# A change to a kernel

A Trainium2 kernel in Tile. Each change is traced through the code before it is run; then its result is given, and at the end why.

## The inputs

From the reference program:

~~~python
D_MODEL = 1024
BATCH = 1
SEQ = 512
DEPTH = 2
HEAD_DIM = 64
CONV_CH = 256
CONV_K = 31
SC_CH = 256
SC_K = 3
SWA_Q_HEADS = 4
SWA_KV_HEADS = 2
WINDOW = 128
BLOCK = 128
FOX_HEADS = 4
N_BUCKETS = 32
MAX_DISTANCE = 128
D_FF = 2816
N_BRANCH = 4
EPS = 1e-6
NEG_INF = -1e30
SWA_COLS = (SWA_Q_HEADS + 2 * SWA_KV_HEADS) * HEAD_DIM
FOX_COLS = 3 * FOX_HEADS * HEAD_DIM + FOX_HEADS
_SIZES = (CONV_CH, CONV_CH,
          SC_CH, SC_CH, SC_CH,
          SWA_Q_HEADS * HEAD_DIM, SWA_KV_HEADS * HEAD_DIM, SWA_KV_HEADS * HEAD_DIM,
          FOX_HEADS * HEAD_DIM, FOX_HEADS * HEAD_DIM, FOX_HEADS * HEAD_DIM, FOX_HEADS,
          N_BRANCH * D_MODEL)
SPLITS = tuple(int(s) for s in np.cumsum(_SIZES)[:-1])
IN_COLS = int(sum(_SIZES))
kernel_name = "hybrid_gated_conformer_shortconv_swa_fox"
_drawn_inputs = setup_inputs
def setup_inputs(seed: int = 0) -> dict:
    key = jax.random.key(seed)
    ks = jax.random.split(key, 32)
    L, D = DEPTH, D_MODEL
    return {
        "x": _normal(ks[0], (BATCH, SEQ, D), 1.0),
        "rel_bias": _normal(ks[1], (N_BUCKETS, SWA_Q_HEADS), 0.5),
        "ffn1_norm": 1.0 + _normal(ks[2], (L, D), 0.05),
        "ffn1_w_gate": _normal(ks[3], (L, D, D_FF), D ** -0.5),
        "ffn1_w_up": _normal(ks[4], (L, D, D_FF), D ** -0.5),
        "ffn1_w_down": _normal(ks[5], (L, D_FF, D), D_FF ** -0.5),
        "mix_norm": 1.0 + _normal(ks[6], (L, D), 0.05),
        "w_in": _normal(ks[7], (L, D, IN_COLS), D ** -0.5),
        "b_forget": 3.0 + _normal(ks[8], (L, FOX_HEADS), 0.5),
        "conf_dw": _normal(ks[9], (L, CONV_K, CONV_CH), CONV_K ** -0.5),
        "conf_dw_b": _normal(ks[10], (L, CONV_CH), 0.02),
        "conf_ln_g": 1.0 + _normal(ks[11], (L, CONV_CH), 0.05),
        "conf_ln_b": _normal(ks[12], (L, CONV_CH), 0.02),
        "conf_w_out": _normal(ks[13], (L, CONV_CH, D), CONV_CH ** -0.5),
        "sc_conv": _normal(ks[14], (L, SC_K, SC_CH), SC_K ** -0.5),
        "sc_w_out": _normal(ks[15], (L, SC_CH, D), SC_CH ** -0.5),
        "swa_q_norm": 1.0 + _normal(ks[16], (L, HEAD_DIM), 0.05),
        "swa_k_norm": 1.0 + _normal(ks[17], (L, HEAD_DIM), 0.05),
        "swa_sink": _normal(ks[18], (L, SWA_Q_HEADS), 0.5),
        "swa_w_o": _normal(ks[19], (L, SWA_Q_HEADS * HEAD_DIM, D), (SWA_Q_HEADS * HEAD_DIM) ** -0.5),
        "fox_q_norm": 1.0 + _normal(ks[20], (L, HEAD_DIM), 0.05),
        "fox_k_norm": 1.0 + _normal(ks[21], (L, HEAD_DIM), 0.05),
        "fox_w_o": _normal(ks[22], (L, FOX_HEADS * HEAD_DIM, D), (FOX_HEADS * HEAD_DIM) ** -0.5),
        "w_out": _normal(ks[23], (L, D, D), D ** -0.5),
        "ffn2_norm": 1.0 + _normal(ks[24], (L, D), 0.05),
        "ffn2_w_gate": _normal(ks[25], (L, D, D_FF), D ** -0.5),
        "ffn2_w_up": _normal(ks[26], (L, D, D_FF), D ** -0.5),
        "ffn2_w_down": _normal(ks[27], (L, D_FF, D), D_FF ** -0.5),
    }
def setup_inputs(seed=0):
    import zlib
    import numpy as np
    out = dict(_drawn_inputs(seed))
    spreads = {}
    factors = {'conf_dw_b': 3.4,
     'conf_ln_b': 7.088,
     'swa_q_norm': 8.0,
     'swa_k_norm': 8.0,
     'swa_sink': 29.626,
     'fox_q_norm': 6.609,
     'fox_k_norm': 5.872}
    for name, (base, spread) in spreads.items():
        noise = np.random.default_rng([zlib.crc32(name.encode()), seed]).standard_normal(out[name].shape)
        drawn = base * np.exp(spread * noise) if base else spread * noise
        out[name] = __import__('jax').numpy.asarray(drawn.astype(out[name].dtype))
    for name, factor in factors.items():
        out[name] = (out[name] * factor).astype(out[name].dtype)
    return out
~~~

## The kernel

This version passes the check below. Parts that the changes do not touch are left out, as marked.

~~~python
from collections import deque
from contextlib import ExitStack
import numpy as np
import concourse.bass as bass
from concourse import mybir
F32 = mybir.dt.float32
F32R = mybir.dt.float32r
BF16 = mybir.dt.bfloat16
I32 = mybir.dt.int32
AF = mybir.ActivationFunctionType
ALU = mybir.AluOpType
AX = mybir.AxisListType
P = 128
S = 512
NB = 4
D = 1024
# ... lines 17 to 23 stand in the diff
O_DW = 24
O_DWB = O_DW + 62
O_LNG = O_DWB + 2
O_LNB = O_LNG + 2
O_SC = O_LNB + 2
O_AQ = O_SC + 6
O_AK, O_FQ, O_FK = O_AQ + 1, O_AQ + 2, O_AQ + 3
O_SK = O_AK + 3
O_BF = O_SK + 4
NPAR = O_BF + 4
C_ONE = 0
C_ID = 128
# ... lines 36 to 38 left out
C_OH = 641
C_NEG = C_OH + 384
NCST = C_NEG + 384
SWA_PAIRS = ((0, 2), (1, 3))
NMM = 4
ZORDER = ("ca0", "cb0", "ca1", "cb1", "sc0", "A", "sx0", "sb0", "V", "sc1", "F", "sx1", "sb1")
GROUPS = {"A": 384, "V": 388, "F": 512}
NMM = 4
def _trunk(tc, xin, wst, wa, wv, wf, par, relb, cst, out):
    nc = tc.nc
    ctx = ExitStack()
    odd = ctx.enter_context(tc.tile_pool(name="odd", bufs=1))
# ... lines 51 to 60 stand in the diff
    def PSB():
        uid[0] += 1
        return psp.tile([P, S], F32, tag="bg", bufs=8 - NMM, name=f"bg_{uid[0]}")
    def TP():
        return T([P, S], F32, "tp", 4)
    def SP():
        return T([P, S], F32, "sp", 3)
# ... lines 68 to 74 stand in the diff
    def step(g):
        try:
            next(g)
            return True
        except StopIteration:
            return False
    def spawn(g):
        if step(g):
            active.append(g)
    def tick(start=0, nsmall=0):
        active[:] = [g for g in list(active) if step(g)]
        for _ in range(start):
            if waiting:
                spawn(waiting.popleft())
        for _ in range(nsmall):
            if small:
                small.popleft()()
    V, A = nc.vector, nc.scalar
    mm = nc.tensor.matmul
    unit = [None]
    after_unit = mybir.DependencyInfo(mybir.DependencyClass.Sync, mybir.DependencyReason.DATA)
    def stt(o, i0, s, i1, a, b):
        return V.scalar_tensor_tensor(out=o, in0=i0, scalar=s, in1=i1, op0=a, op1=b)
    def ts(o, i0, s1, s2, a, b=None):
        if b is None:
            V.tensor_scalar(out=o, in0=i0, scalar1=s1, scalar2=None, op0=a)
        else:
            V.tensor_scalar(out=o, in0=i0, scalar1=s1, scalar2=s2, op0=a, op1=b)
    x = [T([P, S], F32, f"x{k}") for k in range(KD)]
    pt_ = T([P, 2 * NPAR], F32, "par")
    ct = T([P, C_OH], F32, "cst")
    nc.sync.dma_start(pt_, par)
    ones = ct[:, C_ONE:C_ONE + P]
    one = ct[:, C_1:C_1 + 1]
    ident = ct[:, C_ID:C_ID + P]
    tri = ct[:, C_TRI:C_TRI + 2 * P]
    def pc(l, o, n=1):
# ... lines 112 to 151 stand in the diff
            for i in range(2):
                nc.sync.dma_start(ts_[i][0][:, sl], wst[i, :, sl])
            for k in (1, 2, 3) if h == 0 else (4, 5, 6, 7):
                nc.sync.dma_start(x[k], xin[:, k, :])
        nc.sync.dma_start(ct, cst[:, 0:C_OH])
        norm_split(st, 0)
        for h in range(2):
            sl = slice(512 * h, 512 * h + 512)
            for t in ts_:
# ... lines 161 to 172 stand in the diff
        mm(ps, lhsT=w[0], rhs=xx[0], start=first, stop=False)
        mm(ps, lhsT=w[0], rhs=xx[1], start=False, stop=False)
        unit[0] = mm(ps, lhsT=w[1], rhs=xx[0], start=False, stop=last)
    def split(o_hi, o_lo, src):
        A.copy(o_hi, src)
        V.tensor_sub(o_lo, src, f(o_hi))
    def rsq(v, n):
        r, t = SM(n), SM(n)
        ri = r.bitcast(I32)
        ts(ri, v.bitcast(I32), 1, None, ALU.logical_shift_right)
        ts(ri, ri, -1, 0x5F3759DF, ALU.mult, ALU.add)
        for _ in range(3):
            stt(t, r, -0.5, r, ALU.mult, ALU.mult)
            V.tensor_mul(t, t, v)
            stt(r, t, 1.5, r, ALU.add, ALU.mult)
        return r
    def row_factor(src, scale, eps, res):
        ps = PSB()
        for j in range(NB):
            mm(ps[:, j:j + 1], lhsT=src[:, j * P:(j + 1) * P], rhs=one, start=True, stop=True)
        v = SM(NB)
        ts(v, ps[:, 0:NB], scale, eps, ALU.mult, ALU.add)
        r = rsq(v, NB)
        yield
        ps = PSB()
        for j in range(NB):
            nc.tensor.transpose(ps[:, j * P:(j + 1) * P], r[:, j:j + 1].to_broadcast([P, P]), ident)
        A.copy(res, ps)
    class Norm:
        pass
    def norm_begin(l, off):
        st = Norm()
# ... lines 205 to 214 stand in the diff
        norm_sq(st, k)
    def norm_sq(st, k):
        if st.ss is None:
            st.ss = LT(24, F32)
            A.activation(st.ss, x[k], AF.Square)
        else:
            sq = TP()
            A.activation(sq, x[k], AF.Square)
            V.tensor_add(st.ss, st.ss, sq)
    def norm_end(st):
        st.rb = LT(28, F32)
        yield
        yield from row_factor(st.ss, 1.0 / D, EPS, st.rb)
    def renorm(st):
# ... lines 229 to 236 stand in the diff
    def proj(st, w, ps):
        for k in range(KD):
            mm3(ps, (w[0][:, k, :], w[1][:, k, :]), st.x[k], k == 0, k == KD - 1)
    def proj2(st, wa, pa, wb, pb):
        for k in range(KD):
            for w, ps in ((wa, pa), (wb, pb)):
                mm3(ps, (w[0][:, k, :], w[1][:, k, :]), st.x[k], k == 0, k == KD - 1)
            if k in (4, 6):
                tick()
    def down(hs, mg, nk, after):
        pss = [PSM() for _ in range(4)]
        for kc in range(nk):
            w = kt(nextw(), S)
            for c in range(4):
                for kk in range(2):
                    mm3(pss[c], (w[0][:, kk, c * P:(c + 1) * P], w[1][:, kk, c * P:(c + 1) * P]),
                        hs[2 * kc + kk], kc == 0 and kk == 0, kc == nk - 1 and kk == 1)
# ... lines 254 to 284 stand in the diff
                    norm_split(nxt, d)
                if last and fin is not None:
                    fin(d)
            for mg in range(2):
# ... lines 289 to 294 stand in the diff
    def setup():
        V.tensor_copy(idb, ident)
        V.tensor_copy(cmb, ct[:, C_CM:C_CM + P])
        rt = T([32, 4], F32, "rt")
        nc.gpsimd.dma_start(rt, relb)
        oh = TP()
        nc.gpsimd.dma_start(oh[0:32, 0:384], cst[0:32, C_OH:C_OH + 384])
        ng = TP()
        nc.gpsimd.dma_start(ng[0:4, 0:384], cst[0:4, C_NEG:C_NEG + 384])
        yield
        yield
        ps = PSB()
        mm(ps[0:4, 0:384], lhsT=rt, rhs=oh[0:32, 0:384], start=True, stop=True)
        br = TP()
        V.tensor_add(br[0:4, 0:384], ps[0:4, 0:384], ng[0:4, 0:384])
        scr = tc.dram_tile([4, P * 385], F32, name="toep")
        dst = bass.AP(tensor=scr.tensor, offset=scr.offset, ap=[[P * 385, 4], [385, P], [1, 384]])
        nc.gpsimd.dma_start(dst, br[0:4, 0:384].rearrange("p (o c) -> p o c", o=1).to_broadcast([4, P, 384]))
# ... lines 313 to 325 stand in the diff
                    tc.add_manual_dep(i.ins, unit[0].ins.name, after_unit, reason="paced")
            return go
        def glu(c, pa, pb):
            sg, ca = TP(), TP()
            V.tensor_mul(ca, pa, st.rb)
            if c == 0:
                V.tensor_mul(sg, pb, st.rb)
# ... lines 333 to 339 stand in the diff
            small.extend(conv_tap(c, j) for j in range(31))
            if c == 1:
                small.append(lambda: spawn(layernorm()))
        confT = []
        def layernorm():
            q0, q1, r = SP(), SP(), SP()
            V.tensor_add(q0, cacc[0], cacc[1])
            yield
            ps = PSB()
            mm(ps, lhsT=ones, rhs=q0, start=True, stop=True)
            for c in range(2):
                stt(cacc[c], ps, -4.0, cacc[c], ALU.mult, ALU.add)
            A.activation(q0, cacc[0], AF.Square)
            A.activation(q1, cacc[1], AF.Square)
# ... lines 354 to 356 left out
            for c in range(2):
                y, sg = TP(), TP()
                V.tensor_mul(y, cacc[c], r)
                ts(y, y, pc(l, O_LNG + c), pc(l, O_LNB + c), ALU.mult, ALU.add)
                A.activation(sg, y, AF.Sigmoid)
                V.tensor_mul(y, y, sg)
                hi, lo = LT(20 + 2 * c), LT(21 + 2 * c)
                split(hi, lo, y)
                confT.append((hi, lo))
                yield
        def qk_rsq(pv, nq, n):
            v = T([P, NB, n], F32, f"v{n}")
            for j in range(NB):
                sq = TP()
                A.activation(sq[:, 0:64 * n], pv[j][:, 0:64 * n], AF.Square)
                V.tensor_reduce(v[:, j, :], sq[:, 0:64 * n].rearrange("p (h c) -> p h c", c=64), AX.X, ALU.add)
            ts(v[:, :, 0:nq], v[:, :, 0:nq], 1.0, 64 * EPS, ALU.mult, ALU.add)
            ts(v[:, :, nq:n], v[:, :, nq:n], 1.0 / 64, EPS, ALU.mult, ALU.add)
            r = rsq(v.rearrange("p j h -> p (j h)"), NB * n)
            return r.rearrange("p (j h o) -> p j h o", j=NB, o=1)
        def qk_put(ps, g, hi, lo, done):
            A.activation(hi, ps, AF.Identity, scale=g)
            stt(lo, ps, g, f(hi), ALU.mult, ALU.subtract)
            done.append((hi, lo))
        cum = {}
        def forget():
            z = fl.rearrange("p j h -> p (j h)")
            ab, e, w, t = SM(16), SM(16), SM(16), SM(16)
            ts(ab, z, -1.0, None, ALU.mult)
            V.tensor_tensor(out=ab, in0=ab, in1=z, op=ALU.min)
            A.activation(e, ab, AF.Exp)
            ts(w, e, 1.0, None, ALU.add)
            A.activation(t, w, AF.Ln)
            stt(e, w, -1.0, e, ALU.add, ALU.subtract)
# ... lines 391 to 393 left out
            stt(t, z, 0.0, t, ALU.min, ALU.subtract)
            cq, ck = T([P, NB, 4, 2], F32, "cq"), T([P, NB, 4, 2], F32, "ck")
# ... lines 396 to 400 left out
            ps = PSB()
            mm(ps[:, 0:16], lhsT=tri[:, 0:P], rhs=t, start=True, stop=False)
            for j in range(1, NB):
                mm(ps[:, 4 * j:16], lhsT=tri[:, P:2 * P], rhs=t[:, 0:16 - 4 * j], start=False, stop=j == NB - 1)
            c = ps[:, 0:16].rearrange("p (j h o) -> p j h o", j=NB, o=1)
            V.tensor_copy(cq[:, :, :, 0:1], c)
            ts(ck[:, :, :, 1:2], c, -1.0, None, ALU.mult)
            cum["q"], cum["k"] = cq, ck
        fo = [(None, None), (None, None)]
        ptile = {}
        def fox_unit(h, i):
                W = (i + 1) * P
                N = max(W, 256)
                qs_ = slice(i * P, (i + 1) * P)
                ps = PSB()
                (qh, ql), (kh, kl) = qf[h], qf[4 + h]
                mm(ps[:, 0:N], lhsT=qh[:, qs_], rhs=kh[:, 0:N], start=True, stop=False)
                mm(ps[:, qs_], lhsT=idb, rhs=cmb, start=False, stop=False)
                mm(ps[:, 0:N], lhsT=qh[:, qs_], rhs=kl[:, 0:N], start=False, stop=False)
                mm(ps[:, 0:N], lhsT=ql[:, qs_], rhs=kh[:, 0:N], start=False, stop=True)
                nm, sm = SM(1), SM(1)
                V.tensor_reduce(nm, ps[:, 0:W], AX.X, ALU.max, negate=True)
                p = SP()
                A.activation(p[:, 0:W], ps[:, 0:W], AF.Exp, bias=nm, accum_out=sm)
                V.reciprocal(sm, sm)
# ... lines 426 to 433 stand in the diff
                for j in range(i + 1):
                    nc.tensor.transpose(pT[:, j * P:(j + 1) * P], p[:, j * P:(j + 1) * P], ident)
                split(ptile["h"][:, i, 0:i + 1, :].rearrange("p j c -> p (j c)"),
                      ptile["l"][:, i, 0:i + 1, :].rearrange("p j c -> p (j c)"), pT[:, 0:W])
        def fox_out(h):
                yield
                t, r = h // 2, slice(64 * (h % 2), 64 * (h % 2) + 64)
                if h % 2 == 0:
                    fo[t] = (LT(16 + 2 * t), LT(17 + 2 * t))
                ps = PSB()
                for j in range(NB):
                    q0 = min(j, 2)
                    v0, v1 = (z[:, j, P + t * P:P + (t + 1) * P] for z in (vh, vl))
                    p0, p1 = ptile["h"][:, q0:, j, :], ptile["l"][:, q0:, j, :]
                    o = ps[:, q0 * P:]
                    mm(o, lhsT=v0, rhs=p0, start=j == 0, stop=False)
                    mm(o, lhsT=v0, rhs=p1, start=False, stop=False)
                    mm(o, lhsT=v1, rhs=p0, start=False, stop=j == NB - 1)
                split(fo[t][0][r, :], fo[t][1][r, :], ps[r, :])
        qa = []
        so = [(None, None), (None, None)]
        stile = {}
        nsk = SM(4)
        ts(nsk, pc(l, O_SK, 4), -1.0, None, ALU.mult)
        def swa_unit(pr, n):
                W = P if n == 0 else 256
                nb = W // P
                qs_ = slice(n * P, (n + 1) * P)
                c0 = max(n - 1, 0) * P
                (qh, ql), (kh, kl) = qa[pr], qa[2]
                s = SP().rearrange("p (h k) -> p h k", h=2)
                for hf in range(2):
                    r = slice(64 * hf, 64 * hf + 64)
                    ps = PSB()
                    mm3(ps[:, 0:256], (qh[r, qs_], ql[r, qs_]), (kh[r, c0:c0 + 256], kl[r, c0:c0 + 256]),
                        True, True)
                    V.tensor_add(s[:, hf, 0:W], ps[:, 0:W], bias[:, 2 * pr + hf, 256 - W:256])
                mx, es, sm = SM(2), SM(2), SM(2)
                V.tensor_reduce(mx, s[:, :, 0:W], AX.X, ALU.max, negate=True)
                V.tensor_tensor(out=mx, in0=mx, in1=nsk[:, 2 * pr:2 * pr + 2], op=ALU.min)
                for hf in range(2):
                    h1 = slice(hf, hf + 1)
                    A.activation(es[:, h1], pc(l, O_SK + 2 * pr + hf), AF.Exp, bias=mx[:, h1])
                    A.activation(s[:, hf, 0:W], s[:, hf, 0:W], AF.Exp, bias=mx[:, h1], accum_out=sm[:, h1])
                V.tensor_add(sm, sm, es)
                V.reciprocal(sm, sm)
                for hf in range(2):
                    A.activation(s[:, hf, 0:W], s[:, hf, 0:W], AF.Identity, scale=sm[:, hf:hf + 1])
# ... lines 482 to 489 stand in the diff
                for hf in range(2):
                    for b in range(nb):
                        nc.tensor.transpose(pT[:, hf * W + b * P:hf * W + (b + 1) * P],
                                            s[:, hf, b * P:(b + 1) * P], ident)
                sl = (slice(0, 1), slice(1, 3), slice(3, 5), slice(5, 8, 2))[n]
                split(stile["h"][:, :, sl, :], stile["l"][:, :, sl, :],
                      pT[:, 0:2 * W].rearrange("p (h b c) -> p h b c", h=2, b=nb))
        def swa_out(pr):
                yield
                yield
                so[pr] = (LT(26 + 2 * pr), LT(27 + 2 * pr))
                for hf in range(2):
                    r = slice(64 * hf, 64 * hf + 64)
                    ps = PSB()
                    for n_, j in enumerate((0, 2, 1, 3)):
                        q0 = min(j, 2) * P
                        v0, v1 = vh[:, j, 0:P], vl[:, j, 0:P]
                        p0 = stile["h"][:, hf, 2 * j:2 * j + 2, :]
                        p1 = stile["l"][:, hf, 2 * j:2 * j + 2, :]
                        o = ps[:, q0:q0 + 256]
                        mm(o, lhsT=v0, rhs=p0, start=n_ == 0, stop=False, skip_group_check=True)
                        mm(o, lhsT=v0, rhs=p1, start=False, stop=False, skip_group_check=True)
                        mm(o, lhsT=v1, rhs=p0, start=False, stop=n_ >= 2, skip_group_check=True)
                    split(so[pr][0][r, :], so[pr][1][r, :], ps[r, :])
# ... lines 514 to 520 stand in the diff
            pv = [PSM() for _ in range(NB)]
            for kc in range(4):
                w = kt(nextw(), n)
                for j in range(NB):
                    sl = slice(j * P, (j + 1) * P)
                    for kk in range(2):
                        xh, xl = st.x[2 * kc + kk]
                        mm3(pv[j][:, 0:n], (xh[:, sl], xl[:, sl]), (w[0][:, kk, :], w[1][:, kk, :]),
                            kc == 0 and kk == 0, kc == 3 and kk == 1)
                if kc < 3:
                    tick(1, 1)
            if z == "V":
                for j in range(NB):
                    split(vh[:, j, :], vl[:, j, :], pv[j][:, 0:384])
                    V.tensor_add(fl[:, j, :], pv[j][:, 384:388], pc(l, O_BF, 4))
                spawn(forget())
            elif z == "A":
# ... lines 538 to 540 left out
            tick(1, 1)
        def qk_a(pv):
            zs = [LT(4 + j, F32) for j in range(NB)]
            for j in range(NB):
                A.copy(zs[j][:, 0:384], pv[j][:, 0:384])
            r = qk_rsq(pv, 4, 6)
            for j in range(NB):
                z = zs[j][:, 0:384].rearrange("p (h c) -> p h c", c=64)
                V.tensor_mul(z, z, r[:, j].to_broadcast([P, 6, 64]))
            for _ in range(4):
                yield
            for t, o in enumerate((O_AQ, O_AQ, O_AK)):
                yield
                ps = PSB()
                for j in range(NB):
                    nc.tensor.transpose(ps[:, j * P:(j + 1) * P], zs[j][:, t * P:(t + 1) * P], ident)
                qk_put(ps, pc(l, o), LT(16 + 2 * t), LT(17 + 2 * t), qa)
            for pr in range(2):
                waiting.extend(swa_unit(pr, n) for n in range(NB))
                waiting.append(swa_out(pr))
        def qk_f(pv):
            zs = [[LT(j, F32)[:, 0:264].rearrange("p (h c) -> p h c", c=66),
                   LT(4 + j, F32)[:, 0:264].rearrange("p (h c) -> p h c", c=66)] for j in range(NB)]
            for j in range(NB):
                for s_ in range(2):
                    A.copy(zs[j][s_][:, :, 0:64], pv[j][:, 256 * s_:256 * s_ + 256].rearrange("p (h c) -> p h c", c=64))
            r = qk_rsq(pv, 4, 8)
            for j in range(NB):
# ... lines 569 to 571 left out
            for _ in range(4):
                yield
            for j in range(NB):
                V.tensor_copy(zs[j][0][:, :, 64:66], cum["q"][:, j])
                V.tensor_copy(zs[j][1][:, :, 64:66], cum["k"][:, j])
            for t in range(8):
                if t % 2 == 0:
                    yield
                ps = PSB()
                for j in range(NB):
                    nc.tensor.transpose(ps[0:66, j * P:(j + 1) * P], zs[j][t // 4][:, t % 4, :], ident)
                b = 8 + 2 * t if t < 4 else 22 + 2 * t
                qk_put(ps[0:66, :], pc(l, (O_FQ, O_FK)[t // 4])[0:66], LT(b)[0:66, :], LT(b + 1)[0:66, :], qf)
            for h in range(4):
                waiting.extend(fox_unit(h, i) for i in range(NB))
                waiting.append(fox_out(h))
        def evacuate(z, ps):
            c = int(z[-1])
            if z in ("ca0", "ca1"):
                zp[z] = ps
# ... lines 592 to 598 stand in the diff
            elif z in ("sx0", "sx1"):
                su = zp["su"]
                V.tensor_mul(su[:, 2:2 + S], su[:, 2:2 + S], ps)
            else:
                su, t = zp["su"], TP()
                A.activation(t, su[:, 0:S], AF.Identity, scale=pc(l, O_SC + 3 * c))
                for j in (1, 2):
                    stt(t, su[:, j:j + S], pc(l, O_SC + 3 * c + j), t, ALU.mult, ALU.add)
                V.tensor_mul(t, t, ps)
                hi, lo = LT(22 + 2 * c), LT(23 + 2 * c)
                split(hi, lo, t)
                scT.append((hi, lo))
        wa, wb = kt(nextw()), kt(nextw())
        pa, pb_ = PSM(), PSM()
# ... lines 613 to 615 left out
        for z in ZORDER[2:]:
            if z in GROUPS:
                group(z)
                continue
            w, ps = kt(nextw()), PSM()
# ... lines 621 to 624 left out
            tick(1, 1)
# ... lines 626 to 628 left out
        def branch(ops, kind, rates):
            for mg in range(2):
                wo = kt(nextw(), S)
                for c in range(4):
                    d = 4 * mg + c
                    w, pg, pp = kt(nextw()), PSM(), PSM()
                    proj(st, w, pg)
# ... lines 636 to 638 left out
                    sg = TP()
                    A.activation(sg, pg, AF.Tanh, scale=0.5)
                    if kind == 0:
                        mg_[d] = LT(d, F32)
                        stt(mg_[d], sg, 1.0, pp, ALU.add, ALU.mult)
                    else:
                        stt(sg, sg, 1.0, pp, ALU.add, ALU.mult)
                        V.tensor_add(mg_[d], mg_[d], sg)
                    if kind == 3:
                        hi, lo = LT(mslots[d]), LT(mslots[d] + 1)
                        split(hi, lo, mg_[d])
                        mT.append((hi, lo))
                    tick(*rates)
        branch(scT, 0, (2, 2))
        branch(so, 1, (2, 3))
        while waiting:
            tick(2)
        branch(fo, 2, (0, 4))
        while active:
            tick(0, 9)
        branch(confT, 3, (0, 0))
        def after(d, ps):
            stt(x[d], ps, 0.5, x[d], ALU.mult, ALU.add)
            norm_split(nxt, d)
# ... lines 663 to 668 stand in the diff
    ps = PSB()
    for _ in range(13):
        mm(ps, lhsT=warm[:, 0:P], rhs=warm, start=True, stop=True)
    st = norm_begin(0, O_N1)
    load_first()
    for l in range(2):
        sm_ = norm_begin(l, O_NM)
        ffn(st, sm_, first=l == 0)
        s2 = norm_begin(l, O_N2)
        mixer(l, sm_, s2)
        if l == 0:
            st = norm_begin(1, O_N1)
            ffn(s2, st)
        else:
            ffn(s2, None, lambda d: nc.sync.dma_start(out[:, d, :], x[d]))
    ctx.close()
def _buckets():
    d = np.arange(P)
    big = 16 + (np.log(np.maximum(d, 1).astype(np.float32) / np.float32(16))
                / np.float32(np.log(8.0)) * np.float32(16)).astype(np.int32)
    return np.where(d < 16, d, np.minimum(big, 31))
def _constants():
    c = np.zeros((P, NCST), np.float32)
    p = np.arange(P)
    c[:, C_ONE:C_ONE + P] = 1.0 / D
    c[:, C_ID:C_ID + P] = np.eye(P)
    c[:, C_TRI:C_TRI + P] = p[:, None] <= p[None]
    c[:, C_TRI + P:C_TRI + 2 * P] = 1.0
    c[:, C_CM:C_CM + P] = np.where(p[None] <= p[:, None], 0.0, NEG)
# ... lines 698 to 701 left out
        if 0 <= dist < P:
            c[b[dist], C_OH + e] = 1.0
        else:
            c[:, C_NEG + e] = NEG
    return c
def _tiles_k8(w):
    n = w.shape[1] // P
    return w.reshape(KD, P, n, P).transpose(2, 1, 0, 3).reshape(n, P, 1024)
def _tiles_k2(w):
    kc = w.shape[0] // 256
    return w.reshape(kc, 2, P, 2, S).transpose(3, 0, 2, 1, 4).reshape(2, kc, P, 1024)
# ... lines 713 to 723 stand in the diff
    rep = lambda a: np.broadcast_to(a[None], (P, a.shape[0]))
    col = lambda a: np.tile(a, 2)[:, None]
    one = lambda a: np.concatenate([a, np.ones_like(a)])[:, None]
    for l in range(2):
        w = i["w_in"][l]
        ffn(l, 1)
        sl = lambda a, n=P: np.arange(a, a + n)
        cols = {"V": np.concatenate([sl(1664), sl(2304, 256), sl(2560, 4)]), "F": sl(1792, 512),
                "A": np.concatenate([sl(1280 + 64 * h, 64) for p in SWA_PAIRS for h in p] + [sl(1536)])}
        for c in range(2):
            for z, o in (("ca", 0), ("cb", 256), ("sb", 512), ("sc", 768), ("sx", 1024)):
                cols[f"{z}{c}"] = sl(o + P * c)
        chunks.extend(_tiles_k8(w[:, np.concatenate([cols[z] for z in ZORDER if z not in GROUPS])]))
        for z, n in GROUPS.items():
            groups[z].append(w[:, cols[z]].reshape(4, 2, P, n).transpose(0, 2, 1, 3).reshape(4, P, 2 * n))
        gates = _tiles_k8(w[:, 2564:])
        so = i["swa_w_o"][l].reshape(4, 64, D)[[0, 2, 1, 3]].reshape(256, D)
        for b, wo in ((1, i["sc_w_out"][l]), (2, so), (3, i["fox_w_o"][l]), (0, i["conf_w_out"][l])):
            o = _tiles_k2(wo)
            for mg in range(2):
                chunks.append(o[mg, 0])
                chunks.extend(gates[b * 8 + 4 * mg:b * 8 + 4 * mg + 4])
        o = _tiles_k2(i["w_out"][l])
        for mg in range(2):
            chunks.extend(o[mg])
        ffn(l, 2)
        par += [i["ffn1_norm"][l].reshape(KD, P).T, i["mix_norm"][l].reshape(KD, P).T,
                i["ffn2_norm"][l].reshape(KD, P).T]
        par += [i["conf_dw"][l][:, c * P:(c + 1) * P].T for c in range(2)]
        par += [i[n][l].reshape(2, P).T for n in ("conf_dw_b", "conf_ln_g", "conf_ln_b")]
        par += [i["sc_conv"][l][:, c * P:(c + 1) * P].T for c in range(2)]
# ... lines 755 to 757 left out
    return {
        "xin": i["x"][0].T.reshape(KD, P, S).transpose(1, 0, 2),
        "wst": np.stack(chunks),
        "wa": np.concatenate(groups["A"]),
        "wv": np.concatenate(groups["V"]),
        "wf": np.concatenate(groups["F"]),
        "par": np.concatenate(par, axis=1),
# ... lines 765 to 767 left out
def kernel(**inputs):
# ... lines 769 to 774 left out
    for name, a in _arrays({k: np.asarray(v) for k, v in inputs.items()}).items():
        a = np.ascontiguousarray(a)
        arrays[name] = a
        args.append(nc.dram_tensor(name, a.shape, mybir.dt.from_np(a.dtype), kind="ExternalInput").ap())
    args.append(nc.dram_tensor("out", (P, KD, S), F32, kind="ExternalOutput").ap())
# ... lines 780 to 783 left out
    return np.ascontiguousarray(got.transpose(1, 0, 2).reshape(D, S).T)[None]
~~~

## The check

Each version is built for the chip and then run in the instruction-level simulator with its race detector on. The run must end, and the outputs must be finite and agree with the reference within bounds. A version can fail by a data race, a semaphore race, a deadlock, NaN or inf, wrong values, a read of memory that it has not written, or a refusal by the build. The simulator fills memory that was never written with NaN and refuses most reads of bytes that still belong to an earlier tile. Tile gives a tile its slot at its first write; tiles of one tag take their slots in the order in which the code first writes them, while other ready work may be reordered; a deadlock over slots is found when the kernel is built.

## Change 1, to the kernel above

~~~diff
--- before.py
+++ after.py
@@ -17,7 +17,9 @@
 KD = 8
 FF = 2816
 NF = 22
-HALVES = ((0, 12), (12, 22))
+SEGS = ((0, 8), (8, 16), (16, 22))
+NSTD = 4
+B11, B21, B22, T1, T3, T2, T4 = range(0, 1792, 256)
 EPS = 1e-6
 NEG = -1e30
 O_N1, O_NM, O_N2 = 0, 8, 16
@@ -51,10 +53,18 @@
     sb = ctx.enter_context(tc.tile_pool(name="sb", bufs=1))
     psp = ctx.enter_context(tc.tile_pool(name="ps", bufs=1, space=bass.MemoryType.PSUM))
     uid = [0]
-    def T(shape, dt, tag, bufs=1):
+    stage = {}
+    def T(shape, dt, tag, bufs=1, pool=None):
         uid[0] += 1
         n = int(np.prod(shape[1:])) * (2 if dt == BF16 else 4)
-        return (odd if n % 2048 else sb).tile(shape, dt, tag=tag, bufs=bufs, name=f"{tag}_{uid[0]}")
+        pool = stage[pool] if pool else odd if n % 2048 else sb
+        return pool.tile(shape, dt, tag=tag, bufs=bufs, name=f"{tag}_{uid[0]}")
+    def open_stage(*names):
+        cx = ExitStack()
+        for n in names:
+            uid[0] += 1
+            stage[n] = cx.enter_context(tc.tile_pool(name=f"{n}{uid[0]}", bufs=1))
+        return cx
     def PSM():
         uid[0] += 1
         return psp.tile([P, S], F32, tag="mm", bufs=NMM, name=f"mm_{uid[0]}")
@@ -68,7 +78,7 @@
     def SM(n):
         return T([P, n], F32, f"sm{n}", 6)
     def LT(i, dt=F32R):
-        return T([P, S], dt, f"L{i}")
+        return T([P, S], dt, f"L{i}", pool=None if i in (24, 28) else "mix")
     def f(ap):
         return ap.bitcast(F32)
     active, waiting, small = [], deque(), deque()
@@ -112,40 +122,128 @@
         return pt_[:, l * NPAR + o:l * NPAR + o + n]
     wg = {"A": wa, "V": wv, "F": wf}
     nchunk = wst.shape[0]
-    sched = []
+    RW, RX = ("ws0", "ws1"), tuple(f"X{i}" for i in range(5))
+    HW, LW, HE, LE = ("h0", "h1", "h2"), ("l0", "l1", "l2"), ("h3", "h4"), ("l3",)
+    items = []
     ci = 0
-    per_ffn = 2 * NF + 2 * (NF // 2)
+    def item(kind, n, srcs, q=False, raw=RW, a1=None, turn=0):
+        items.append((kind, n, srcs, raw, q, a1 or (4 if q else 2), 3 if q else 2, turn))
+    def chunk(kind="w", k=1, **kw):
+        nonlocal ci
+        item(kind, 1024, [wst[ci + i] for i in range(k)], **kw)
+        ci += k
+    def ffn_items():
+        for _ in range(2 * NSTD):
+            chunk()
+        f0, nq, q = len(items), (NF - NSTD) // 2, 0
+        both = RW + RX
+        chunk("A11", q=True)
+        for t0, t1 in SEGS:
+            for t in range(max(t0, NSTD), t1, 2):
+                kw = dict(q=True, raw=both, turn=f0)
+                if q:
+                    chunk("A12", **kw)
+                else:
+                    chunk("A12", q=True)
+                chunk("S2", 2, a1=None if q else 2, **kw)
+                item("S3", 1024, [], **kw)
+                item("S1", 1024, [], **kw)
+                q += 1
+                if q < nq:
+                    chunk("A11", **kw)
+                item("S4", 1024, [], **kw)
+                item("A22", 1024, [], **kw)
+            for _ in range(2 * ((t1 - t0) // 2)):
+                if t1 < NF:
+                    chunk(**kw)
+                else:
+                    chunk()
     for l in range(2):
-        stream = ["w"] * per_ffn
+        ffn_items()
+        kc = {z: 4 * l for z in GROUPS}
         for z in ZORDER:
-            stream += [z] * 4 if z in GROUPS else ["w"]
-        stream += ["w"] * (4 * (2 + 8) + 8 + per_ffn)
-        kc = {z: 4 * l for z in GROUPS}
-        for z in stream:
-            if z == "w":
-                sched.append((1024, wst[ci]))
-                ci += 1
+            if z in GROUPS:
+                for _ in range(4):
+                    item("w", 2 * GROUPS[z], [wg[z][kc[z]]])
+                    kc[z] += 1
             else:
-                sched.append((2 * GROUPS[z], wg[z][kc[z]]))
-                kc[z] += 1
+                chunk()
+        for _ in range(4 * (2 + 8) + 8):
+            chunk()
+        ffn_items()
     assert ci == nchunk
-    loaded = deque()
-    pos = [0]
-    AHEAD = 2
-    def load_one():
-        n, src = sched[pos[0]]
-        pos[0] += 1
-        st = T([P, 1024], F32, "ws", 2)[:, 0:n]
-        wh = T([P, 1024], F32R, "wh", 3)[:, 0:n]
-        wl = T([P, 1024], F32R, "wl", 3)[:, 0:n]
-        nc.sync.dma_start(st, src)
-        split(wh, wl, st)
-        loaded.append((wh, wl))
+    used, seq = {}, [0]
+    def place(names):
+        n = min(names, key=lambda m: used.get(m, 0))
+        seq[0] += 1
+        used[n] = seq[0]
+        return n
+    raws, heads, ready = {}, {}, {}
+    pr, p1, p2, turn = [0], [0], [0], [0]
+    blk = {}
+    def wtile(names, dt):
+        n = place(names)
+        if n in HE + LE:
+            return T([P, 1024], dt, n, pool="ffn")
+        return T([P, 1024], dt, *((n,) if n in RX else (n[:-1], 2 if n in RW else 3)))
+    def load_raw(i):
+        kind, n, srcs, raw = items[i][:4]
+        raws[i] = []
+        for src in srcs:
+            t = wtile(raw, F32)[:, 0:n]
+            nc.sync.dma_start(t, src)
+            raws[i].append(t)
+        pr[0] = i + 1
+    def make_head(i):
+        kind, n, _, _, q = items[i][:5]
+        while pr[0] <= i:
+            load_raw(pr[0])
+        r = raws.pop(i)
+        if kind == "S2":
+            blk["A21"], blk["A22"] = r
+            s1, s2 = T([P, 1024], F32, "X5"), T([P, 1024], F32, "X6")
+            V.tensor_add(s1, *r)
+            V.tensor_add(s2, s1, blk["A11"])
+            blk["S1"], blk["S2"], src = s1, s2, s2
+        elif kind == "S3":
+            src = T([P, 1024], F32, "X7")
+            V.tensor_add(src, blk["A11"], blk["A21"])
+        elif kind == "S4":
+            src = blk["S2"]
+            V.tensor_add(src, src, blk["A12"])
+        elif r:
+            blk[kind] = src = r[0]
+        else:
+            src = blk[kind]
+        hi = wtile(HW + HE if q else HW, F32R)[:, 0:n]
+        A.copy(hi, src)
+        heads[i] = (src, hi)
+        p1[0] = i + 1
+    def make_rest(i):
+        src, hi = heads.pop(i)
+        lo = wtile(LW + LE if items[i][4] else LW, F32R)[:, 0:items[i][1]]
+        V.tensor_sub(lo, src, f(hi))
+        ready[i] = (hi, lo)
+        p2[0] = i + 1
+    def nextw():
+        n = turn[0]
+        while True:
+            i, j = p1[0], p2[0]
+            if i < len(items) and i <= n + items[i][5] and i - j < 2:
+                make_head(i)
+                while pr[0] < len(items) and pr[0] <= i + 3 and items[pr[0]][7] and items[pr[0]][7] <= n:
+                    load_raw(pr[0])
+            elif j < i and j <= n + items[j][6]:
+                make_rest(j)
+            else:
+                break
+        turn[0] += 1
+        return ready.pop(n)
     def load_first():
         ts_ = []
         for i in range(2):
-            pos[0] += 1
-            ts_.append((T([P, 1024], F32, "ws", 2), T([P, 1024], F32R, "wh", 3), T([P, 1024], F32R, "wl", 3)))
+            ts_.append((wtile(RW, F32), wtile(HW, F32R), wtile(LW, F32R)))
+            pr[0] = p1[0] = p2[0] = i + 1
         nc.sync.dma_start(x[0], xin[:, 0, :])
         for h in range(2):
             sl = slice(512 * h, 512 * h + 512)
@@ -161,12 +259,9 @@
                 split(t[1][:, sl], t[2][:, sl], t[0][:, sl])
             for k in (1, 2, 3) if h == 0 else (4, 5, 6, 7):
                 norm_split(st, k)
-        loaded.extend(t[1:] for t in ts_)
+        for i in range(2):
+            ready[i] = ts_[i][1:]
         spawn(norm_end(st))
-    def nextw():
-        while len(loaded) <= AHEAD and pos[0] < len(sched):
-            load_one()
-        return loaded.popleft()
     def kt(w, c=P):
         return [t.rearrange("p (k c) -> p k c", c=c) for t in w]
     def mm3(ps, w, xx, first, last):
@@ -205,10 +300,13 @@
         st.l, st.off, st.x = l, off, []
         st.ss = None
         return st
+    def xpair(st, k):
+        if k % 2 == 0:
+            st.pair = [T([P, 2 * S], F32R, f"X{k + i}") for i in range(2)]
+        return [t[:, S * (k % 2):S * (k % 2) + S] for t in st.pair]
     def norm_split(st, k):
         g = pc(st.l, st.off + k)
-        hi = T([P, S], F32R, f"xh{k}")
-        lo = T([P, S], F32R, f"xl{k}")
+        hi, lo = xpair(st, k)
         A.activation(hi, x[k], AF.Identity, scale=g)
         stt(lo, x[k], g, f(hi), ALU.mult, ALU.subtract)
         st.x.append((hi, lo))
@@ -229,8 +327,7 @@
         st.x = []
         for k in range(KD):
             y = TP()
-            hi = T([P, S], F32R, f"xh{k}")
-            lo = T([P, S], F32R, f"xl{k}")
+            hi, lo = xpair(st, k)
             stt(y, x[k], pc(st.l, st.off + k), st.rb, ALU.mult, ALU.mult)
             split(hi, lo, y)
             st.x.append((hi, lo))
@@ -254,31 +351,108 @@
                 if kc == nk - 1:
                     after(4 * mg + c, pss[c])
     def ffn(st, nxt, fin=None, first=False):
-        for hi_, (t0, t1) in enumerate(HALVES):
-            hs = []
-            def hidden(t, pg, pu, rb):
-                sg, us = TP(), TP()
-                V.tensor_mul(sg, pg, rb)
-                A.activation(sg, sg, AF.Silu)
-                V.tensor_mul(us, pu, rb)
-                V.tensor_mul(us, us, sg)
-                i = 2 * (t - t0)
-                h, hl = LT(i), LT(i + 1)
-                split(h, hl, us)
-                hs.append((h, hl))
-            for t in range(t0, t1):
+        cx = open_stage("ffn", "tf")
+        T([P, 16], F32, "off", pool="tf")
+        th = [T([P, 1792], F32R, f"th{k}", pool="tf") for k in range(4)]
+        tl = [T([P, 1792], F32R, f"tl{k}", pool="tf") for k in range(4)]
+        def halves(k):
+            y = T([P, 2 * S], F32, "cc", 2, pool="ffn")
+            ta, tb = SP(), SP()
+            for i in range(2):
+                stt(y[:, S * i:S * i + S], x[k + 4 * i], pc(st.l, st.off + k + 4 * i), st.rb, ALU.mult, ALU.mult)
+            b = [y[:, 256 * i:256 * i + 256] for i in range(4)]
+            split(th[k][:, B11:B11 + 256], tl[k][:, B11:B11 + 256], b[0])
+            V.tensor_sub(ta[:, 0:256], b[0], b[1])
+            V.tensor_sub(ta[:, 256:S], b[1], b[3])
+            A.copy(th[k][:, B21:B21 + S], y[:, S:2 * S])
+            A.copy(th[k][:, T1:T1 + S], ta)
+            stt(tb[:, 0:256], ta[:, 0:256], -1.0, b[3], ALU.mult, ALU.subtract)
+            V.tensor_add(tb[:, 256:S], b[2], tb[:, 0:256])
+            A.copy(th[k][:, T2:T2 + S], tb)
+            for o, src in ((B21, y[:, S:2 * S]), (T1, ta), (T2, tb)):
+                V.tensor_sub(tl[k][:, o:o + S], src, f(th[k][:, o:o + S]))
+        def product(ps, w, o, first=False):
+            for s in range(2):
+                for k in range(4):
+                    c = slice(256 * k + P * s, 256 * k + P * s + P)
+                    d, t0, t1 = ps[:, 256 * s:256 * s + 256], th[k][:, o:o + 256], tl[k][:, o:o + 256]
+                    mm(d, lhsT=w[0][:, c], rhs=t0, start=first and s == 0 and k == 0, stop=False,
+                       skip_group_check=True)
+                    mm(d, lhsT=w[0][:, c], rhs=t1, start=False, stop=False, skip_group_check=True)
+                    mm(d, lhsT=w[1][:, c], rhs=t0, start=False, stop=s == 1 and k == 3, skip_group_check=True)
+        def gu(t):
+            return t.rearrange("p (s c) -> p s c", s=2)
+        def begin():
+            w, a, c11 = nextw(), PSB(), SP()
+            product(a, w, B11, True)
+            A.copy(c11, a)
+            return a, c11
+        nxtq = [None]
+        hs = []
+        def put(us):
+            i = 2 * len(hs)
+            h, hl = (T([P, S], F32R, f"hs{j}", pool="ffn") for j in (i, i + 1))
+            split(h, hl, us)
+            hs.append((h, hl))
+        def hidden(pg, pu, rb):
+            sg, us = TP(), TP()
+            V.tensor_mul(sg, pg, rb)
+            A.activation(sg, sg, AF.Silu)
+            V.tensor_mul(us, pu, rb)
+            V.tensor_mul(us, us, sg)
+            put(us)
+        def quad(t):
+            a, c11 = nxtq[0] or begin()
+            w, b = nextw(), PSM()
+            product(b, w, B21, True)
+            V.tensor_add(c11, c11, b)
+            w = nextw()
+            product(a, w, T2)
+            cc = T([P, 2 * S], F32, "cc", 2, pool="ffn").rearrange("p (s h c) -> p s h c", s=2, h=2)
+            A.copy(cc[:, :, 0, :], gu(a))
+            w, c = nextw(), PSM()
+            product(c, w, T3, True)
+            w = nextw()
+            product(a, w, T1)
+            A.copy(cc[:, :, 1, :], gu(a))
+            V.tensor_sub(cc[:, :, 1, :], gu(c), cc[:, :, 1, :])
+            nxtq[0] = begin() if t + 2 < NF else None
+            w = nextw()
+            product(a, w, B22)
+            sg = TP()
+            A.activation(sg[:, 0:256], c11[:, 0:256], AF.Silu)
+            A.activation(sg[:, 256:S], a[:, 0:256], AF.Silu)
+            V.tensor_mul(sg[:, 0:256], sg[:, 0:256], c11[:, 256:S])
+            V.tensor_mul(sg[:, 256:S], sg[:, 256:S], a[:, 256:S])
+            put(sg)
+            w = nextw()
+            product(c, w, T4)
+            V.tensor_sub(cc[:, :, 0, :], gu(c), cc[:, :, 0, :])
+            sg = TP()
+            A.activation(sg, cc[:, 0].rearrange("p h c -> p (h c)"), AF.Silu)
+            V.tensor_mul(sg, sg, cc[:, 1].rearrange("p h c -> p (h c)"))
+            put(sg)
+        for t0, t1 in SEGS:
+            hs.clear()
+            for t in range(t0, min(NSTD, t1)):
                 wg, wu = kt(nextw()), kt(nextw())
                 pg, pu = PSM(), PSM()
                 if t < 1:
                     proj2(st, wg, pg, wu, pu)
                 else:
+                    halves(t)
                     proj(st, wg, pg)
                     proj(st, wu, pu)
                 if first and t == 0:
                     spawn(setup())
-                hidden(t, pg, pu, st.rb)
+                if t == 0:
+                    halves(0)
+                hidden(pg, pu, st.rb)
                 tick()
-            last = hi_ == 1
+            for t in range(max(NSTD, t0), t1, 2):
+                quad(t)
+                tick()
+            last = t1 == NF
             def after(d, ps):
                 stt(x[d], ps, 0.5, x[d], ALU.mult, ALU.add)
                 if last and nxt is not None:
@@ -289,6 +463,7 @@
                 down(hs, mg, (t1 - t0) // 2, after)
             if last and nxt is not None:
                 spawn(norm_end(nxt))
+        cx.close()
     idb = T([P, P], BF16, "idb")
     cmb = T([P, P], BF16, "cmb")
     bias = T([P, 4, 256], F32, "bias")
@@ -313,13 +488,14 @@
         src = bass.AP(tensor=scr.tensor, offset=scr.offset + 127, ap=[[384, P], [P * 385, 4], [1, 256]])
         nc.gpsimd.dma_start(bias, src)
     def mixer(l, st, nxt):
+        cx = open_stage("mix", "modd")
         cacc = [None, None]
         uu = [None, None]
         def conv_tap(c, j):
             def go():
                 w, src = pc(l, O_DW + c * 31 + j), uu[c][:, j:j + S]
                 if j == 0:
-                    cacc[c] = T([P, S], F32, f"cacc{c}")
+                    cacc[c] = T([P, S], F32, f"cacc{c}", pool="mix")
                     A.activation(cacc[c], src, AF.Identity, bias=pc(l, O_DWB + c), scale=w)
                 else:
                     i = stt(cacc[c], src, w, cacc[c], ALU.mult, ALU.add)
@@ -333,7 +509,7 @@
                 A.activation(sg, sg, AF.Sigmoid)
             else:
                 A.activation(sg, pb, AF.Sigmoid)
-            u = T([P, 30 + S], F32, f"u{c}")
+            u = T([P, 30 + S], F32, f"u{c}", pool="modd")
             uu[c] = u
             V.memset(u[:, 0:30], 0.0)
             V.tensor_mul(u[:, 30:30 + S], ca, sg)
@@ -426,8 +602,8 @@
                 A.activation(p[:, 0:W], p[:, 0:W], AF.Identity, scale=sm)
                 yield
                 if i == 0:
-                    ptile["h"] = T([P, 2048], F32R, "pth").rearrange("p (q j c) -> p q j c", q=4, j=4)
-                    ptile["l"] = T([P, 2048], F32R, "ptl").rearrange("p (q j c) -> p q j c", q=4, j=4)
+                    ptile["h"] = T([P, 2048], F32R, "pth", pool="mix").rearrange("p (q j c) -> p q j c", q=4, j=4)
+                    ptile["l"] = T([P, 2048], F32R, "ptl", pool="mix").rearrange("p (q j c) -> p q j c", q=4, j=4)
                     V.memset(f(ptile["h"][:, 2, 3, :]), 0.0)
                     V.memset(f(ptile["l"][:, 2, 3, :]), 0.0)
                 pT = PSB()
@@ -482,8 +658,8 @@
                 yield
                 yield
                 if n == 0:
-                    stile["h"] = T([P, 2048], F32R, "pth").rearrange("p (h s c) -> p h s c", h=2, s=8)
-                    stile["l"] = T([P, 2048], F32R, "ptl").rearrange("p (h s c) -> p h s c", h=2, s=8)
+                    stile["h"] = T([P, 2048], F32R, "pth", pool="mix").rearrange("p (h s c) -> p h s c", h=2, s=8)
+                    stile["l"] = T([P, 2048], F32R, "ptl", pool="mix").rearrange("p (h s c) -> p h s c", h=2, s=8)
                     V.memset(f(stile["h"][:, :, 6, :]), 0.0)
                     V.memset(f(stile["l"][:, :, 6, :]), 0.0)
                 pT = PSB()
@@ -514,7 +690,7 @@
         zp = {}
         qf = []
         scT = []
-        vh, vl = T([P, NB, 384], F32R, "vh"), T([P, NB, 384], F32R, "vl")
+        vh, vl = (T([P, NB, 384], F32R, n, pool="mix") for n in ("vh", "vl"))
         fl = T([P, NB, 4], F32, "fl")
         def group(z):
             n = GROUPS[z]
@@ -592,7 +768,7 @@
             elif z in ("cb0", "cb1"):
                 glu(c, zp[f"ca{c}"], ps)
             elif z in ("sc0", "sc1"):
-                su = T([P, 2 + S], F32, "su")
+                su = T([P, 2 + S], F32, "su", pool="modd")
                 zp["su"] = su
                 V.memset(su[:, 0:2], 0.0)
                 A.copy(su[:, 2:2 + S], ps)
@@ -663,6 +839,7 @@
         for mg in range(2):
             down(mT, mg, 4, after)
         spawn(norm_end(nxt))
+        cx.close()
     warm = T([P, 2 * S], BF16, "sp", 3)[:, 0:S]
     V.memset(warm, 0.0)
     A.activation(SM(1), warm[:, 0:1], AF.Silu)
@@ -713,11 +890,20 @@
 def _arrays(i):
     chunks, groups = [], {z: [] for z in GROUPS}
     def ffn(l, n):
-        g, u = _tiles_k8(i[f"ffn{n}_w_gate"][l]), _tiles_k8(i[f"ffn{n}_w_up"][l])
+        wg, wu = i[f"ffn{n}_w_gate"][l], i[f"ffn{n}_w_up"][l]
+        g, u = _tiles_k8(wg), _tiles_k8(wu)
         d = _tiles_k2(i[f"ffn{n}_w_down"][l])
-        for t0, t1 in HALVES:
-            for t in range(t0, t1):
-                chunks.extend([g[t], u[t]])
+        def block(k, t):
+            b = np.stack([w[512 * k:512 * k + 512, P * t:P * t + P].reshape(4, P, P) for w in (wg, wu)])
+            return b.transpose(2, 1, 0, 3).reshape(P, 1024)
+        for t in range(NSTD):
+            chunks.extend([g[t], u[t]])
+        chunks.append(block(0, NSTD))
+        for t0, t1 in SEGS:
+            for t in range(max(t0, NSTD), t1, 2):
+                chunks.extend([block(1, t), block(0, t + 1), block(1, t + 1)])
+                if t + 2 < NF:
+                    chunks.append(block(0, t + 2))
             for mg in range(2):
                 chunks.extend(d[mg, t0 // 2:t1 // 2])
     par = []
~~~

### Trace

1. The diff, hunk by hunk.
   - `HALVES` gives way to `SEGS`, `NSTD = 4` and the column offsets `B11..T4`.
   - `T` gains `pool`. `open_stage` opens the pools ffn/tf or mix/modd. `LT` goes to mix except for L24 and L28.
   - The weight stream becomes `items`, served by `load_raw`, `make_head` and `make_rest`. Tags are ws(2), h(3), l(3), X0..X7, and h3, h4, l3 in ffn.
   - `norm_split` and `renorm` store pairs in X0..X7.
   - `ffn` gains `halves`, `product` and `quad`, with tiles th, tl, cc and hs, and banks a, b and c.
   - cacc, pth, ptl, vh and vl move to mix; u and su move to modd. `_arrays` gains `block`.

2. Does consumption match the item order? `quad` consumes A11 (`begin`), then B21, T2, T3, T1, the next `begin`, B22, T4. The items are A12, S2, S3, S1, A11, S4, A22. In `_arrays` the chunks are block(0,4), then block(1,t), block(0,t+1), block(1,t+1), block(0,t+2). S2 takes two chunks, and S3, S1, S4 and A22 take none. Down chunks number 8, 8 and 6, as in `d[mg, t0//2:t1//2]`. The orders agree.

3. Is the algebra right? `ta` = B11-B12 and B12-B22. `tb` = B12-B11-B22, then B21 plus that. The offsets 256, 768 and 1280 hold (B21,B22), (T1,T3) and (T2,T4).
   - a = A11B11 + (A11+A21+A22)(B12-B11-B22). Call this U.
   - Adding (A21+A22)(B11-B12) leaves A11B12-A11B22-(A21+A22)B22.
   - c = (A11+A21)(B12-B22), and c minus that a gives A21B12+A22B22, which is C22.
   - Adding S4·B22, with S4 = A11+A12+A21+A22, makes a = A11B12+A12B22, which is C12.
   - c + A22·T4 - U gives A21B11+A22B21, which is C21. C11 = A11B11+A12B21. All four are right.

4. Layout: `transpose(2, 1, 0, 3)` puts columns at 256k+128s, as `product` slices them. s=0 is gate and s=1 is up. `cc` is (s,h,c), so `cc[:, 0]` is gate over both token halves. `halves` already multiplies by `st.rb` and the norm weight, so no later factor is missing.

5. PSUM bits: the start matmul (s=0, k=0) clears the bank's bits. The first s=1 write then finds clear bits and overwrites. Later products into `a` with start=False find set bits and add, and the engine copies in between change no bits (the Trainium skill, PSUM page). Each bank is 512 fp32. s=1,k=0 reads the same w and th[0] as the start matmul, so it is not ready earlier. DVE operations here take at most one PSUM input: `V.tensor_add(c11, c11, b)`, `V.tensor_sub(.., gu(c), ..)`. Legal.

6. PSUM slots: bg has 4 and at most two are held (a and the next a). mm has 4; b and c are finished before `down` takes four. SP has 3: c11 and the next c11, or ta and tb in `halves`. cc has 2 and `quad` uses one.

7. First reads: `st.rb` is read by `halves(0)` after `proj2`, whose ticks at k=4 and 6 carry `row_factor` to `A.copy(res, ps)`. th columns 0..1791 are all written: 256 + 512·3 = 1792, and tl likewise. `halves(0..3)` are emitted before the first `quad`, and x is changed only in `after`, later. This closes.

8. X tags: may X0..X4 be overwritten while `st.x` is needed? The first raw with `both` is S2 at f0+2, a1=2, so its head comes at turn f0, inside `quad(4)`, after every `proj`. Last-segment down chunks use RW only, so `norm_split(nxt, d)` meets only finished X tiles. `xpair` runs for k=0..7 in order, so each odd k has its pair.

9. h and l depth: q heads reach n+4, which is 5 live tiles against 3+h3+h4. Rests reach n+3, which is 4 against 3+l3. At a return to plain chunks, head e+1 comes at n>=e-1; the oldest of h0..h2 is at worst item e-2, already emitted. Two `nextw` calls in a row keep 4 live in 3 slots for plain chunks, yet items n and n+1 are already made, so their matmuls can run and free one.

10. Raw lifetimes: A11 for the next quad is held in `blk["A11"]` across the down chunks. Does the seven-name rotation hit it?
   - Segment 0: ws a, ws b, X0, X1, X2, X3, X4, a, then A11(8) in b, d1..d5 in X0..X4, d6 in a, d7 in b. Tag ws has 2 buffers and d6's can be freed.
   - Segment 1: A11(16) lands in X2, then d1 X3, d2 X4, d3 a, d4 b, d5 X0, d6 X1, d7 X2. This is a single-buffer tag.

11. So d7's DMA waits for the S2 and S3 adds at t=16, which the code emits later. Is there a cycle? Those adds need A21 and A22, in ws after d3 and d4, and fresh X5, X6, X7, whose earlier tiles ended at t=14. None needs d7, its h or l tile, or the down matmuls behind it. The DMAs and adds are other ready work that may be placed ahead of d7. The wait is acyclic, though it leans on that reordering.

12. In-place S4: `V.tensor_add(src, src, blk["A12"])` rewrites X6. `i - j < 2` forces S2's rest to be emitted first. A12's raw is replaced in `blk` only at item +8, after S4 at +6. A22's head at +7 precedes the next S2 at +9.

13. Space in bytes.
   - sb: x 16384, tp 8192, sp 6144, X 32768, ws 8192, h and l 24576, L24+L28 4096, bias 4096, together 104448.
   - ffn: h3, h4, l3 12288, cc 8192, hs 32768, together 53248. tf: 64+57344 = 57408. Stage 110656.
   - mix+modd: up to 36 L tags 73728, cacc 4096, pth/ptl 16384, vh/vl 12288, u/su 6392, together 112888.
   - With sb and about 6412 of odd, the mixer stage totals 223748, the same as the old kernel under the same tag count. The FFN stage totals 221516, below it. If L25 is unused the mixer loses 2048 and the FFN stage is still lower. Both are near the limit, but the old total was accepted.

14. Stage closing: generators alive past `cx.close()` are `norm_end` and `setup`, which use L28, SM, PSB and TP, not stage pools. The branch loops drain `waiting` and `active` before the mixer closes.

15. Weighing: no certain fault was met. The riskiest new access is d7's raw in X2 while A11(16) is still to be read. It is closed by `V.tensor_add(src, blk["A11"], blk["A21"])`, whose inputs do not depend on d7. A slot deadlock there is the main remaining risk, with tight space next. The forecast is a pass.

Verdict before the run: it passes the check (chance of passing: 70 in 100).

### Result

The version passed the check. It also gave the right result on a Trainium2 chip.

## Why change 1 passed

A near version deadlocked:

~~~text
DeadlockException: Deadlock detected!
Tile ws1_774_4859 (needed by I-4860, InstDMACopy from kernel.py::189) is waiting for a slot of tag 'ws1' of pool 'sb' (bufs=1); all of that tag's slots are held by ws1_746_4707.
Tile h2_747_4709 (needed by I-4710, InstTensorCopy from kernel.py::215) is waiting for a slot of tag 'h2' of pool 'sb' (bufs=1); all of that tag's slots are held by h2_714_4540.
Tile ws0_808_5028 (needed by I-5029, InstDMACopy from kernel.py::189) is waiting for a slot of tag 'ws0' of pool 'sb' (bufs=1); all of that tag's slots are held by ws0_792_4960.
If the tiles on a line above must be live at the same time, raise bufs= for their tag or give some of them another tag.
[cut]
~~~

From that version to this one:

~~~diff
--- before.py
+++ after.py
@@ -182,9 +182,14 @@
     pr, p1, p2, turn = [0], [0], [0], [0]
     blk = {}
+    def wtile(names, dt):
+        n = place(names)
+        if n in HE + LE:
+            return T([P, 1024], dt, n, pool="ffn")
+        return T([P, 1024], dt, *((n,) if n in RX else (n[:-1], 2 if n in RW else 3)))
     def load_raw(i):
         kind, n, srcs, raw = items[i][:4]
         raws[i] = []
         for src in srcs:
-            t = T([P, 1024], F32, place(raw))[:, 0:n]
+            t = wtile(raw, F32)[:, 0:n]
             nc.sync.dma_start(t, src)
             raws[i].append(t)
@@ -211,6 +216,5 @@
         else:
             src = blk[kind]
-        pn = place(HW + HE if q else HW)
-        hi = T([P, 1024], F32R, pn, pool="ffn" if pn in HE else None)[:, 0:n]
+        hi = wtile(HW + HE if q else HW, F32R)[:, 0:n]
         A.copy(hi, src)
         heads[i] = (src, hi)
@@ -218,6 +222,5 @@
     def make_rest(i):
         src, hi = heads.pop(i)
-        pn = place(LW + LE if items[i][4] else LW)
-        lo = T([P, 1024], F32R, pn, pool="ffn" if pn in LE else None)[:, 0:items[i][1]]
+        lo = wtile(LW + LE if items[i][4] else LW, F32R)[:, 0:items[i][1]]
         V.tensor_sub(lo, src, f(hi))
         ready[i] = (hi, lo)
@@ -240,5 +243,5 @@
         ts_ = []
         for i in range(2):
-            ts_.append((T([P, 1024], F32, place(RW)), T([P, 1024], F32R, place(HW)), T([P, 1024], F32R, place(LW))))
+            ts_.append((wtile(RW, F32), wtile(HW, F32R), wtile(LW, F32R)))
             pr[0] = p1[0] = p2[0] = i + 1
         nc.sync.dma_start(x[0], xin[:, 0, :])
~~~

The likeliest break was a slot deadlock in the weight stream, because `place` fixes a name when the code is written. For `ws`, `h` and `l` the passing kernel turns that name into one shared tag: `(n[:-1], 2 if n in RW else 3)`. A new tile may then take whichever slot of its group is free.

In the near version `T([P, 1024], F32, place(raw))` and `T([P, 1024], F32R, pn, ...)` made `ws0`, `ws1` and `h2` tags with `bufs=1`. Its message shows `ws1_774_4859` waiting for `ws1_746_4707`, `h2_747_4709` for `h2_714_4540` and `ws0_808_5028` for `ws0_792_4960`. A copy into the waiting `h2` tile is likely one of the readers that hold `ws1_746_4707`. The message is cut, so the whole cycle is not shown.

One place where fixed names could hurt is `A11(8)`. It falls in `ws1`, stays live across the down chunks, and is followed there by the seventh down chunk. With shared `ws`, that chunk can use the slot freed by the sixth. That this spot made the cycle is not shown.

The deciding rule is the message's: a tile waits for a slot of its own tag when all of that tag's slots are held. X0 to X4 remain single-slot, and the build found no cycle there.

The trace in hindsight. The forecast was right. Steps 10 and 11 decided it: "Tag ws has 2 buffers and d6's can be freed" is the shared-slot point, but it got one clause, and steps 11 and 15 put the main risk in X2. The rotation recounts as written: `A11(8)` in ws1, `A11(16)` and d7 in X2. One detail of step 14 is false: `setup` is not alive past `cx.close()`. It has two yields and is spawned at t=0 of the first FFN, so the tick at the end of t=1 finishes it; only `norm_end` outlives a stage. The step's conclusion stands. The sums of step 13 recount to 223748 and 221516 bytes. The pass settles its space doubt and step 11's lean on reordering. The near version's cycle itself stays unlocated.

To carry over. When weight tiles with unequal lifetimes rotate through names, check whether each name is its own `bufs=1` tag or shares a tag with several slots, and follow the longest-held tile to the next one given its name.
